# A change to a kernel

A Trainium2 kernel in raw Bass. Each change is traced through the code before it is run; then its result is given, and at the end why.

## The inputs

From the reference program:

~~~python
D_MODEL = 2048
BATCH = 1
SEQ = 512
DEPTH = 2
N_MIXERS = 4
MIX_WIDTH = D_MODEL
GROUP_WIDTH = MIX_WIDTH // N_MIXERS
HEAD_DIM = 128
N_HEADS = GROUP_WIDTH // HEAD_DIM
GLA_DK = HEAD_DIM // 2
GLA_DV = HEAD_DIM
GLA_RANK = 16
GLA_GATE_NORM = 16.0
GLA_CHUNK = 64
SWA_KV_HEADS = N_HEADS // 2
SWA_WINDOW = 128
DIFF_DQK = HEAD_DIM // 2
DIFF_BLOCK = 128
GDN_CONV = 4
GDN_CHUNK = 64
NORM_EPS = 1e-6
PROJ_SIZES = (
    N_HEADS * GLA_DK, N_HEADS * GLA_DK, N_HEADS * GLA_DV, GLA_RANK, GROUP_WIDTH,
    N_HEADS * HEAD_DIM, SWA_KV_HEADS * HEAD_DIM, SWA_KV_HEADS * HEAD_DIM, GROUP_WIDTH,
    N_HEADS * 2 * DIFF_DQK, N_HEADS * 2 * DIFF_DQK, N_HEADS * HEAD_DIM, GROUP_WIDTH,
    3 * GROUP_WIDTH, N_HEADS, N_HEADS, GROUP_WIDTH,
)
PROJ_WIDTH = 7192
kernel_name = "hybrid_parallel_heads_gla_swa_diff_gdn"
_drawn_inputs = setup_inputs
def setup_inputs(seed: int = 0) -> dict:
    key = jax.random.key(seed)
    ks = jax.random.split(key, 20)
    f32 = jnp.float32
    nrm = lambda k, shape: jax.random.normal(k, shape, f32)
    dt = jnp.exp(jax.random.uniform(ks[17], (DEPTH, N_HEADS), f32) * (math.log(0.1) - math.log(0.001)) + math.log(0.001))
    return {
        'x': nrm(ks[0], (BATCH, SEQ, D_MODEL)),
        'norm_g': 1.0 + 0.02 * nrm(ks[1], (DEPTH, D_MODEL)),
        'w_in': nrm(ks[2], (DEPTH, D_MODEL, PROJ_WIDTH)) * D_MODEL ** -0.5,
        'w_out': nrm(ks[3], (DEPTH, MIX_WIDTH, D_MODEL)) * MIX_WIDTH ** -0.5,
        'gla_w_lr2': nrm(ks[4], (DEPTH, GLA_RANK, N_HEADS * GLA_DK)) * GLA_RANK ** -0.5,
        'gla_b_lr2': 0.1 * nrm(ks[5], (DEPTH, N_HEADS * GLA_DK)),
        'gla_norm_g': 1.0 + 0.02 * nrm(ks[6], (DEPTH, GLA_DV)),
        'swa_q_norm_g': 1.0 + 0.02 * nrm(ks[7], (DEPTH, HEAD_DIM)),
        'swa_k_norm_g': 1.0 + 0.02 * nrm(ks[8], (DEPTH, HEAD_DIM)),
        'swa_sinks': nrm(ks[9], (DEPTH, N_HEADS)),
        'diff_q_norm_g': 1.0 + 0.02 * nrm(ks[10], (DEPTH, DIFF_DQK)),
        'diff_k_norm_g': 1.0 + 0.02 * nrm(ks[11], (DEPTH, DIFF_DQK)),
        'diff_lambda': 0.1 * nrm(ks[12], (DEPTH, 4, DIFF_DQK)),
        'diff_subln_g': 1.0 + 0.02 * nrm(ks[13], (DEPTH, HEAD_DIM)),
        'gdn_conv_w': nrm(ks[14], (DEPTH, GDN_CONV, 3 * GROUP_WIDTH)) * GDN_CONV ** -0.5,
        'gdn_A_log': jnp.log(jax.random.uniform(ks[15], (DEPTH, N_HEADS), f32, 1.0, 16.0)),
        'gdn_dt_bias': dt + jnp.log(-jnp.expm1(-dt)),
        'gdn_norm_g': 1.0 + 0.02 * nrm(ks[16], (DEPTH, HEAD_DIM)),
    }
def setup_inputs(seed=0):
    import zlib
    import numpy as np
    out = dict(_drawn_inputs(seed))
    spreads = {}
    factors = {'gla_b_lr2': 3.2,
     'gla_norm_g': 6.782,
     'swa_q_norm_g': 8.0,
     'swa_k_norm_g': 8.0,
     'diff_q_norm_g': 8.0,
     'diff_k_norm_g': 8.0,
     'diff_lambda': 4.35,
     'diff_subln_g': 8.0,
     'gdn_norm_g': 7.168,
     'swa_sinks': 64.0}
    for name, (base, spread) in spreads.items():
        noise = np.random.default_rng([zlib.crc32(name.encode()), seed]).standard_normal(out[name].shape)
        drawn = base * np.exp(spread * noise) if base else spread * noise
        out[name] = __import__('jax').numpy.asarray(drawn.astype(out[name].dtype))
    for name, factor in factors.items():
        out[name] = (out[name] * factor).astype(out[name].dtype)
    return out
~~~

## The kernel

This version passes the check below. Parts that the changes do not touch are left out, as marked.

~~~python
import math
from contextlib import ExitStack
import concourse.bass as bass
import numpy as np
from concourse import mybir
F32 = mybir.dt.float32
F32R = mybir.dt.float32r
U8 = mybir.dt.uint8
ALU = mybir.AluOpType
ACT = mybir.ActivationFunctionType
AX = mybir.AxisListType
P = 128
DEPTH, SEQ, D_MODEL = 2, 512, 2048
TILES = SEQ // P
KT = D_MODEL // P
GW = 512
HEADS, HD, DK = 4, 128, 64
CH = 64
# ... lines 19 to 25 left out
CHUNKS = ["dq", "dk", "dv", "dz", "bz", "az", "aq", "av", "bq", "bkv", "cq", "ck", "cv", "cz"]
GATES = ("dz", "az", "bz", "cz")
OUT_GROUPS = [3, 0, 1, 2]
IN_KTS = len(CHUNKS) * KT
OUT_KTS = TILES * 3 * HEADS
LAST_KTS = TILES * HEADS
LAYER_KTS = IN_KTS + OUT_KTS + LAST_KTS
PAIRS = LAYER_KTS // 2
RAW, HI, RING = 3, 3, 4
FIRST_HI = KT // 2
NSM = RANK + 2 * HEADS
SM = 32
SMALL_ROWS = P - 8
SLOT = dict(dq=4, dk=5, dv=8, dz=3, bz=4, az=5, aq=6, av=7, bq=11, bkv=9, cq=3, ck=11, cv=12, cz=5)
Y_TURNED = dict(dz=10, az=13)
QT_SLOT = 8
FIRST_SLOT, SLOTS = 3, 11
# ... lines 43 to 50 stand in the diff
NPR = 14 + 4 * DK
BLK = 32
SEEN = P + BLK
GAP = 9
class Steps:
    def __init__(self, sem, steps, before=0):
        self.sem, self.steps, self.before = sem, steps, before
        self.place = {s: i + 1 for i, s in enumerate(steps)}
# ... lines 59 to 73 left out
T = range(TILES)
# ... lines 75 to 98 left out
def gdn_dve():
    y = "y0 y1 y2 y3".split()
    out = ["0.kn", "1.kn"] + [f"{t}.dx{h}" for t in (0, 1) for h in H]
    for u in TWOS:
# ... lines 103 to 108 left out
        out += [f"u{u}.{x}{i}" for i in SUBST for x in ("row", "part", "sum")]
# ... lines 110 to 199 left out
def hybrid_trunk(nc, x, wstream, wsmall, pcol, prow, wlr, cf, masks, out, rows, hops):
    ctx = ExitStack()
    with ctx:
        def sb(name, shape, dt=F32):
            return ctx.enter_context(nc.sbuf_tensor(name, shape, dt))
        def sem(name):
            return ctx.enter_context(nc.semaphore(name))
        slots = sb("slots", [P, SLOTS, TILES, GW])
        actT_hi = sb("actT_hi", [P, KT, SEQ], F32R)
        actT_lo = sb("actT_lo", [P, KT, SEQ], F32R)
        w_raw = sb("w_raw", [P, RAW, 2, GW])
        w_hi = sb("w_hi", [P, HI, 2, GW], F32R)
        w_lo = sb("w_lo", [P, RING, GW], F32R)
        ws = sb("ws", [P, KT * SM])
        halves = sb("halves", [P, 2 * GW + P], F32R)
        zeros = sb("zeros", [P, 1])
        general = sb("general", [P, 2, GW])
        cf_sb = sb("cf_sb", [P, cf.shape[1]])
        mask_sb = sb("mask_sb", [P, masks.shape[1] + P], U8)
        pcol_all = sb("pcol_all", [P, DEPTH, NPC])
        prow_all = sb("prow_all", [P, DEPTH, 12])
        neg_lam = sb("neg_lam", [P, DEPTH])
# ... lines 222 to 234 left out
        xT = slots[:, XSLOT - FIRST_SLOT:XSLOT - FIRST_SLOT + 4].rearrange("p a b c -> p (a b) c")
        sq = slots[:, 11 - FIRST_SLOT:13 - FIRST_SLOT].rearrange("p a b c -> p (a b) c")
        sumsq = slot(10)[:, 0]
        sumsq_hi, sumsq_lo, ones_r = halves[:, 0:GW], halves[:, GW:2 * GW], halves[:, 2 * GW:]
# ... lines 239 to 253 left out
        def heads(ap):
            return ap.unsqueeze(1).broadcast_to([P, HEADS, 128])
        def cols(ap, n=128, parts=P):
            return ap.unsqueeze(2).broadcast_to([parts, ap.shape[1], n])
        acc = [ctx.enter_context(nc.psum_tensor(f"acc{i}", [P, GW], F32)) for i in range(4)]
# ... lines 259 to 264 stand in the diff
        U["QN"] = U["EI"] + (gen[1], unit(9, 1))
        U["SQ"] = slot(13)[:, 2:4].rearrange("p a (h c) -> p (a h) c", h=HEADS)
        two_tt = slot(13)[:, 0:2].rearrange("p a (h c) -> p (a h) c", h=HEADS)
        X2 = slot(13)[:, 2].rearrange("p (n r c) -> p n r c", n=4, r=2)
        X2_by_r = slot(13)[:, 2].rearrange("p (n r c) -> p r n c", n=4, r=2)
# ... lines 270 to 272 left out
        row_blk, part_blk = (mix[2 + i][:, 0:8 * BLK].rearrange("p (n c) -> p n c", n=8) for i in range(2))
# ... lines 274 to 277 left out
        end_y7 = mix[1][:, 0:256].rearrange("p (h c) -> p h c", h=HEADS)
        end_pt = mix[1][:, 256:512].rearrange("p (h c) -> p h c", h=HEADS)
# ... lines 280 to 286 left out
        V = dict(G=s12[:, 128:640].rearrange("p (m c) -> p m c", m=2), EB=s12[:, 640:896],
                 ENB=s13[:, 512:768], EBT=s12[:, 0:128].rearrange("p (j q c) -> p j q c", j=2, q=2),
                 QD=s13[:, 0:256], KI=s13[:, 256:512],
                 GH=halves[:, 0:GW].rearrange("p (m c) -> p m c", m=2),
                 GL=halves[:, GW:2 * GW].rearrange("p (m c) -> p m c", m=2), UPTO=halves[:, 2 * GW:],
                 QKT=(s12[:, 1536:2048], s12[:, 1024:1536]), GATE=unit(13, 3), SQO=gen[1], AT=gen[0],
# ... lines 293 to 297 left out
        W = dict(QT=slot(QT_SLOT), KT=s6[:, 0:1024].rearrange("p (g n) -> p g n", g=2), GATE=unit(6, 3),
# ... lines 299 to 304 left out
        Z = dict(S=((f10[0], f10[1]), (f10[2], f10[3])), WT=(unit(4, 0), unit(4, 1)), OS=unit(4, 2), SQO=unit(4, 3),
                 WTS=slot(4)[:, 0:2].rearrange("p a (n c) -> p (a n) c", c=P),
                 LONG_WTS=slot(9).rearrange("p a (n c) -> p (a n) c", c=P), LONG_S=(slot(10), slot(8)),
                 YT=s13[:, GW:4 * GW].rearrange("p (h n) -> p h n", h=HEADS),
# ... lines 309 to 311 left out
        sa, sb2, sc, sd, se = (stat[:, 32 + 4 * i:36 + 4 * i] for i in range(5))
        cden = stat[:, 52:60]
        lam_exp = stat[:, 88:88 + 2 * DEPTH]
        rsb_q, rsb_k = stat[:, 64:80], stat[:, 80:88]
        lam_sums = stat[:, 52:52 + 2 * DEPTH]
# ... lines 317 to 323 stand in the diff
        dve_passed, pe_passed = sem("dve_passed"), sem("pe_passed")
        hi_in = [sem(f"hi_in{i}") for i in range(HI)]
        hi_made, half_made = sem("hi_made"), sem("half_made")
        w_ready = sem("w_ready")
        ws_ready = sem("ws_ready")
# ... lines 329 to 331 left out
        kt_done = sem("kt_done")
        acc_ready, acc_free = sem("acc_ready"), sem("acc_free")
        xres_in, xout = [sem(f"xres_in{n}") for n in T], sem("xout")
# ... lines 335 to 337 left out
        N_ACC = len(CHUNKS) + 2 * TILES
        def kt_value(l, kt):
            return l * LAYER_KTS + (RING + kt + 1)
        def acc_free_value(l, q, b):
            return l * (4 * N_ACC) + (4 * q + b + 1)
        def acc_free_after(l, q, b):
            return l * (4 * N_ACC) + (4 * q + b + 5)
        def wait_acc(eng, l, q, b, last_kt):
            if b < 3:
                eng.wait_ge(acc_ready, l * (3 * N_ACC) + (3 * q + b + 1))
            else:
                eng.wait_ge(kt_done, kt_value(l, last_kt))
        def lay(prefix, *parts):
            return [f"{prefix}{p}" for p in parts]
        X_ACT = Steps(sem("x_act"), names("hi", range(4)) + names("sq", range(4)) +
                      [f"{s}{k}" for k in range(4, KT) for s in ("hi", "sq")])
        X_DVE = Steps(sem("x_dve"), [f"lo{k}" for k in range(6)] + ["pair0", "lo6", "g0"] + [f"lo{k}" for k in range(7, 10)] +
                      ["pair1", "four1", "g1", "lo10", "lo11"] + ["pair2"] + [f"lo{k}" for k in range(12, 16)] +
# ... lines 356 to 364 left out
        S_DVE = Steps(sem("setup_dve"), ["smT", "xr", "turned", "ba", "b1", "beta", "nbeta", "av", "sp",
# ... lines 366 to 391 left out
        def _(sp):
            def x_in(n):
                k = X_PIECES[n]
                k = slice(k.start, k.stop)
                sp.dma_start(xT[:, k], x.rearrange("(k p) n -> p k n", p=P)[:, k]).then_inc(xin[n], 16)
            def weights(i):
                if i >= RAW:
                    sp.wait_ge(w_ready, 2 * (i - RAW) + 2)
# ... lines 400 to 413 stand in the diff
                        weights(l * PAIRS + i)
                    if l == 0 and i in (RAW, RAW + 2):
                        x_in(EARLY_X + (i - RAW) // 2)
                    if i == RAW + 2:
                        sp.wait_ge(ws_ready, l + 1)
                        if l:
# ... lines 420 to 425 stand in the diff
            pool.memset(zeros[:, :], 0.0).then_inc(zeros_done, 1)
            def masks():
                pool.wait_ge(masks_in, 16)
                pool.wait_ge(consts_in, 16)
                pool.tensor_copy(mask_sb[:, 0:masks_n], slot(3).rearrange("p a b -> p (a b)")[:, 0:masks_n]) \
                    .then_inc(masks_done, 1)
                pool.tensor_copy(m_upto, upto).then_inc(masks_done, 1)
            def small_weights(l):
# ... lines 434 to 436 left out
                pool.tensor_tensor(each, each, pcol_all[:, l, 0:KT].unsqueeze(2).broadcast_to([P, KT, SM]), ALU.mult) \
                    .then_inc(ws_ready, 1)
            def high_halves(g):
                if g >= HI:
                    pool.wait_ge(kt_done, RING + 2 * (g - HI) + 2)
                pool.dma_start(w_hi[:, g % HI].rearrange("p a n -> p (a n)"),
                               wstream[g:g + 1].rearrange("a p n -> p (a n)")).then_inc(hi_in[g % HI], 16)
            for l in range(DEPTH):
                for i in range(PAIRS):
# ... lines 446 to 450 left out
                    follows = FIRST_HI <= g + 1 < DEPTH * PAIRS
                    dense_only = i < KT // 2 or i >= PAIRS - LAST_KTS // 2
# ... lines 453 to 455 left out
                    if g >= FIRST_HI:
                        pool.wait_ge(hi_in[g % HI], len(range(FIRST_HI + (g - FIRST_HI) % HI, g + 1, HI)) * 16)
                    for k in range(2):
                        n = 2 * g + k
                        if n < 2:
                            continue
                        if n == 2:
                            pool.wait_ge(w_ready, 2)
                        if g < FIRST_HI:
                            pool.wait_ge(hi_made, n + 1)
                        pool.wait_ge(kt_done, n + 1)
                        pool.tensor_tensor(w_lo[:, n % RING], w_raw[:, g % RAW, k], w_hi[:, g % HI, k].bitcast(F32),
                                           ALU.subtract).then_inc(w_ready, 1)
# ... lines 469 to 471 left out
        def _(pe):
            pe.sem_inc(kt_done, RING)
            pe.wait_ge(ones_done, 1)
            for _ in range(4):
                nc.tensor.matmul(mix[3][:, 0:256], smT[:, 0:P], smT[:, 0:256], start=True, stop=True)
# ... lines 477 to 483 stand in the diff
                pe.wait_ge(X_ACT.sem, X_ACT.at(0, f"hi{n}"))
                if n == 0:
                    pe.wait_ge(half_made, 1)
                for b in range(4):
                    if b == (2 if n == 0 else 0):
                        pe.wait_ge(hi_made, n + 1)
                    nc.tensor.matmul(acc[b][:, :], hi[:, cs[b]], actT_hi[:, n], start=(n == 0), stop=False)
                pe.wait_ge(X_DVE.sem, X_DVE.at(0, f"lo{n}"))
                for b in range(4):
                    nc.tensor.matmul(acc[b][:, :], hi[:, cs[b]], actT_lo[:, n], start=False, stop=False)
                pe.wait_ge(w_ready, n + 1)
                for b in range(4):
# ... lines 496 to 506 stand in the diff
                        ahead(k)
                    hi, lo = w_hi[:, n // 2 % HI, n % 2], w_lo[:, n % RING]
                    pe.wait_ge(w_ready, l * LAYER_KTS + (kt0 + k + 1))
                    for b in range(4):
                        if k == 0:
                            pe.wait_ge(acc_free, acc_free_value(l, q, b))
                        c = slice(b * P, b * P + P)
                        a = act_kt + k
                        if turned:
                            terms = [(hi[:, c], actT_hi[:, a]), (hi[:, c], actT_lo[:, a]), (lo[:, c], actT_hi[:, a])]
# ... lines 517 to 524 stand in the diff
                            last.then_inc(acc_ready, 1)
                        if mixer and b % 2 and k >= skip:
                            n = 2 * (k - skip) + b // 2 + 1
# ... lines 528 to 533 stand in the diff
                        pass
            def gate_products(l, u):
                pe.wait_ge(wlr_in, l * 16 + 16)
                for m in (2 * u, 2 * u + 1):
                    last = nc.tensor.matmul(raw_gates[u][:, m % 2], smT[:, m * P:m * P + P],
                                            wlr_sb[:, :], start=True, stop=True)
                last.then_inc(A_PE.sem, A_PE.one(f"p{u}.u"))
            def gdn(l):
                q, k, v = (slot(CONV[c]) for c in ("dq", "dk", "dv"))
                def quarters():
                    for x in range(2):
                        for g in range(2):
                            for j in range(2):
                                for r in range(2):
                                    n = 2 * x + g
                                    yield (x, n, 2 * g + r, slice(CH * j, CH * j + CH), j, slice(CH * r, CH * r + CH), r,
                                           slice(CH * n, CH * n + CH))
# ... lines 551 to 556 left out
                def products(t, bank, lhsT, rhs, step):
                    for h in H:
                        last = nc.tensor.matmul(mh[bank][:, h], lhsT[:, h], rhs[:, h], start=True, stop=True)
# ... lines 560 to 791 left out
                        last = nc.tensor.transpose(mh[2][:, h], Z["S"][h // 2][0][:, 256 * (h % 2):256 * (h % 2) + P],
                                                   ident)
# ... lines 794 to 834 left out
            def x_sums(l):
# ... lines 836 to 838 left out
                nc.tensor.matmul(mix[1][:, :], ones_r, sumsq_hi, start=True, stop=False)
                nc.tensor.matmul(mix[1][:, :], ones_r, sumsq_lo, start=False, stop=True) \
# ... lines 841 to 846 left out
            for l in range(DEPTH):
                def h_ready(k, l=l):
                    if l or k:
                        pe.wait_ge(X_DVE.sem, X_DVE.at(l, f"lo{k}"))
                project(l, 0, 0, KT, 0, turned=True, ahead=h_ready)
# ... lines 852 to 855 left out
                for k in range(0, KT, 4):
                    for i in range(4):
                        rows = slice(SM * i, SM * i + SM)
                        last = nc.tensor.matmul(mix[0][rows, :], ws[:, (k + i) * SM:(k + i) * SM + SM], xT[:, k + i],
                                                start=(k == 0), stop=(k + 4 == KT))
                last.then_inc(S_PE.sem, S_PE.one("small"))
                project(l, 1, KT, KT, 0, turned=True)
                project(l, 2, 2 * KT, KT, 0, turned=True)
                delta = gdn(l)
                project(l, 3, 3 * KT, KT, 0, mixer=delta, stages=GDN_STAGES["dz"], skip=8,
                        last_of=False)
                for t in T:
                    project(l, 4 + t, (4 + t) * KT, KT, 0, mixer=delta, stages=GDN_STAGES[CHUNKS[4 + t]],
                            last_of=t == TILES - 1)
                for t in T:
                    project(l, 8 + t, (8 + t) * KT, KT, 0, mixer=gla(l, t), stages=7, skip=1, spread=0.87)
                for i in range(2):
# ... lines 873 to 875 left out
                    project(l, 12 + i, (12 + i) * KT, KT, 0, mixer=both(), stages=(13, 13)[i], skip=(2, 0)[i],
                            spread=(0.95, 0.85)[i])
                for n in T:
# ... lines 879 to 882 left out
                            pe.wait_ge(S_DVE.sem, S_DVE.at(l, f"ylo{k}"))
                    project(l, 14 + n, IN_KTS + 12 * n, 12, 0, turned=True, ahead=y_ready, mixer=dif(l, TILES - 1 - n),
                            stages=(LONG_STAGES[3], LONG_STAGES[2], 9, 8)[n], skip=(2 if n == 0 else 0),
                            spread=(1.0, 0.8, 0.85, 0.6)[n])
                for n in T:
# ... lines 888 to 894 stand in the diff
            act.sem_inc(xout, 1)
            def take_out(l, c, banks=range(4)):
                q = CHUNKS.index(c)
                for b in banks:
                    wait_acc(act, l, q, b, q * KT + KT - 1)
                    r = xr_half[:, b:b + 1] if c in GATES else xr[:, b, 0:1]
                    nc.scalar.activation(slot(SLOT[c])[:, b], acc[b][:, :], ACT.Copy, scale=r) \
                        .then_inc(acc_free, 1)
# ... lines 903 to 907 left out
            def x_high(l, k):
                if l:
                    n, b = k // 4, k % 4
                    act.wait_ge(acc_free, acc_free_after(l - 1, 18 + n, b))
                    if k >= 12:
                        act.wait_ge(kt_done, kt_value(l - 1, LAYER_KTS - 1))
                elif k in [p.start for p in X_PIECES]:
                    act.wait_ge(xin[[p.start for p in X_PIECES].index(k)], 16)
                nc.scalar.activation(actT_hi[:, k], xT[:, k], ACT.Copy, scale=pcv(l, PC["norm"] + k)) \
                    .then_inc(X_ACT.sem, X_ACT.one(f"hi{k}"))
            def x_square(l, k):
                if k >= 8 and k % 4 == 0:
                    act.wait_ge(X_DVE.sem, X_DVE.at(l, f"g{k//4-2}"))
                nc.scalar.activation(sq[:, k % 8], xT[:, k], ACT.Square).then_inc(X_ACT.sem, X_ACT.one(f"sq{k}"))
            def x_split(l, k):
                x_high(l, k)
                for m in {0: (), 1: (), 2: (), 3: range(4)}.get(k, (k,)):
                    x_square(l, m)
            def x_scale(l):
                s = lambda step: (S_ACT.sem, S_ACT.one(step))
                act.wait_ge(S_PE.sem, S_PE.at(l, "rsum"))
                nc.scalar.activation(rrow, mix[1][:, :], ACT.Ln, bias=eps_t[:, :], scale=1.0 / D_MODEL) \
                    .then_inc(*s("lnr"))
# ... lines 931 to 936 stand in the diff
            def w_hi_first(g):
                if g:
                    act.wait_ge(raw_in[g % RAW], g // RAW * 16 + 16)
                if g >= HI:
                    act.wait_ge(kt_done, RING + 2 * (g - HI) + 2)
                for k in range(2):
# ... lines 943 to 958 stand in the diff
                        act.dma_start(prow_all[:, l], prow[l, 0:12].partition_broadcast(P)).then_inc(params_in, 16)
                        act.dma_start(slot(3)[:, 2 + l, 0:NPR], prow[l].partition_broadcast(P)).then_inc(params_in, 16)
                if k == 12:
                    act.dma_start(cf_sb[:, :], cf).then_inc(consts_in, 16)
                if k == KT - 1:
                    act.dma_start(slot(3).rearrange("p a b -> p (a b)")[:, 0:masks_n], masks).then_inc(masks_in, 16)
            for l in range(DEPTH):
                act.dma_start(wlr_sb[:, :], wlr[l:l + 1].rearrange("a r n -> (a r) n")).then_inc(wlr_in, 16)
                x_scale(l)
                def conv_gate(c):
# ... lines 969 to 971 left out
                    for b in range(4):
                        act.wait_ge(acc_free, acc_free_after(l, q, b))
                        nc.scalar.activation(slot(CONV[c])[:, b], slot(SLOT[c])[:, b], ACT.Copy,
# ... lines 975 to 983 left out
                if l == 0:
                    act.wait_ge(lam_steps, 2 * DEPTH)
                    nc.scalar.activation(lam_exp, lam_sums, ACT.Exp).then_inc(lam_act, 1)
                act.wait_ge(S_DVE.sem, S_DVE.at(l, "ba"))
                nc.scalar.activation(xr_half[:, :], xr[:, :, 0], ACT.Copy, scale=0.5) \
# ... lines 989 to 1008 left out
                nc.scalar.activation(glog[:, :, :].rearrange("p t h -> p (t h)"), logs[:, 0], ACT.Copy) \
# ... lines 1010 to 1022 left out
                def gdn():
# ... lines 1024 to 1040 left out
                    for u in TWOS:
# ... lines 1042 to 1046 left out
                        for t in (a, b):
                            x = t % 2
                            w(D_DVE, f"{t}.nt3")
                            for i in range(P // BLK):
                                r = slice(BLK * i, BLK * i + BLK)
# ... lines 1052 to 1057 left out
                        for i in range(GAP):
                            yield
                            if u == 0 and i < TILES:
                                if i == 0:
                                    act.wait_ge(acc_free, acc_free_after(l, CHUNKS.index("dz"), 3))
# ... lines 1063 to 1073 left out
                        nc.scalar.activation(Y2, y_out, ACT.Copy).then_inc(*s(f"u{u}.y"))
                        for i in range(P // BLK):
                            r = slice(BLK * i, BLK * i + BLK)
                            nc.scalar.activation(two_tt[r, :, r], Y_blk[r], ACT.Copy).then_inc(*s(f"u{u}.td{i}"))
# ... lines 1078 to 1087 left out
                        for x in range(2):
                            nc.scalar.activation(two_tt[0:CH, 4 * x:4 * x + 4, CH:P], end_pt[CH * x:CH * x + CH],
                                                 ACT.Copy).then_inc(*s(f"u{u}.pt{x}"))
# ... lines 1091 to 1135 left out
                for t in T:
# ... lines 1137 to 1176 left out
                    if CHUNKS[8 + t] == "bq":
                        act.wait_ge(acc_free, acc_free_after(l, CHUNKS.index("bq"), 3))
# ... lines 1179 to 1181 left out
                    if CHUNKS[8 + t] == "cq":
                        act.wait_ge(acc_free, acc_free_after(l, CHUNKS.index("cq"), 3))
# ... lines 1184 to 1189 left out
                    if CHUNKS[8 + t] == "bkv":
                        act.wait_ge(acc_free, acc_free_after(l, CHUNKS.index("bkv"), 3))
# ... lines 1192 to 1195 left out
                def y_hi(k):
                    act.wait_ge(kt_done, kt_value(l, IN_KTS - KT + k))
# ... lines 1198 to 1234 left out
                act.wait_ge(acc_free, acc_free_after(l, CHUNKS.index("ck"), 3))
# ... lines 1236 to 1238 left out
                for t in T:
# ... lines 1240 to 1252 left out
                    for i, p in enumerate(TURNED):
# ... lines 1254 to 1262 left out
                    if t == 0:
                        w(B_PE, "pt0")
                        nc.scalar.activation(W["PT"][:, 0:2, 0:P],
                                             mix[0][:, :].rearrange("p (h c) -> p h c", h=2)[:, :, 0:P], ACT.Copy) \
# ... lines 1267 to 1278 left out
                if l:
                    act.wait_ge(xout, l * (16 * TILES) + 1)
                def residual(n):
                    k = slice(4 * n, 4 * n + 4)
                    act.dma_start(xT[:, k], (out if l else x).rearrange("(k p) n -> p k n", p=P)[:, k]) \
# ... lines 1284 to 1296 left out
                for t in back:
# ... lines 1298 to 1322 left out
                    if t == 0:
                        w(C_PE, "t")
                        nc.scalar.activation(Z["WTS"][:, 0:HEADS], mh[2], ACT.Copy).then_inc(*s("wT"))
                        act.wait_ge(CZ_DVE.sem, CZ_DVE.at(l, "t1"))
                        nc.scalar.activation(actT_hi[:, 3 * HEADS:KT, P:SEQ], Z["YT"], ACT.Copy,
# ... lines 1328 to 1336 left out
                act.wait_ge(S_PE.sem, S_PE.at(l, "yT"))
                nc.scalar.activation(actT_hi[:, 3 * HEADS:KT, 0:P], mh[0], ACT.Copy, scale=pcv(l, PC["y"] + 3 * HEADS)) \
                    .then_inc(S_ACT.sem, S_ACT.one("yhiB"))
                o = out.rearrange("(k p) n -> p k n", p=P)
                for n in T:
# ... lines 1342 to 1355 stand in the diff
                dve.sem_inc(dve_passed, 1)
            dve.memset(eps_t[:, :], EPS)
            dve.memset(smT[:, :], 1.0).then_inc(ones_done, 1)
            def lambda_sums():
                dve.wait_ge(params_in, 16 * 2 * DEPTH)
                for l in range(DEPTH):
# ... lines 1362 to 1367 left out
            def lambdas():
# ... lines 1369 to 1371 left out
                dve.wait_ge(lam_steps, 2 * DEPTH + 1)
                dve.tensor_tensor(neg_lam[:, :], neg_lam[:, :], slot(3)[:, 2:2 + DEPTH, PR["linit"]], ALU.subtract) \
# ... lines 1374 to 1379 left out
                dve.tensor_tensor(yc, yc, slot(3)[:, 2:2 + DEPTH, PR["one_less"]:PR["one_less"] + 1]
                                  .broadcast_to([P, DEPTH, 4]), ALU.mult).then_inc(lam_steps, 1)
                dve.wait_ge(lam_steps, 2 * DEPTH + 5)
            def x_lo(l, k):
                dve.wait_ge(X_ACT.sem, X_ACT.at(l, f"hi{k}"))
                dve.scalar_tensor_tensor(actT_lo[:, k], xT[:, k], pcv(l, PC["norm"] + k),
                                         actT_hi[:, k].bitcast(F32), ALU.mult, ALU.subtract) \
# ... lines 1387 to 1395 stand in the diff
                a = 4 * (n % 2)
                dve.wait_ge(X_ACT.sem, X_ACT.at(l, f"sq{4*n+3}"))
                dve.tensor_tensor(sq[:, a:a + 2], sq[:, a:a + 2], sq[:, a + 2:a + 4], ALU.add) \
                    .then_inc(X_DVE.sem, X_DVE.one(f"pair{n}"))
            def x_total(l, n):
# ... lines 1401 to 1403 left out
                if n:
                    dve.tensor_tensor(sq[:, a], sq[:, a], sq[:, a + 1], ALU.add).then_inc(*s("four"))
                    dve.wait_ge(X_DVE.sem, X_DVE.at(l, f"four{n}"))
                    dve.tensor_tensor(sumsq, sumsq, sq[:, a], ALU.add).then_inc(*s("g"))
                else:
                    dve.tensor_tensor(sumsq, sq[:, a], sq[:, a + 1], ALU.add).then_inc(*s("g"))
            def gate(St, l, t, Zs, tmp):
# ... lines 1411 to 1413 left out
                dve.scalar_tensor_tensor(Zs, tmp, 1.0, Zs, ALU.add, ALU.mult).then_inc(St.sem, St.one(f"{t}.g3"))
# ... lines 1415 to 1432 left out
            for l in range(DEPTH):
# ... lines 1434 to 1449 left out
                def turned_out(c):
                    q = CHUNKS.index(c)
                    for b in range(4):
                        wait_acc(dve, l, q, b, q * KT + KT - 1)
                        dve.tensor_tensor(slot(SLOT[c])[:, b], acc[b][:, :], rrow, ALU.mult).then_inc(acc_free, 1)
# ... lines 1455 to 1458 left out
                dve.tensor_tensor(smT[0:SMALL_ROWS, :], mix[0][0:SMALL_ROWS, :], rrow[0:SMALL_ROWS, :], ALU.mult).then_inc(*si("smT"))
                by_block = lambda ap: ap.rearrange("p (t r c) -> p t r c", t=TILES, c=BLK)
                for r in range(P // BLK):
                    rs_ = slice(BLK * r, BLK * r + BLK)
# ... lines 1463 to 1469 left out
                last.then_inc(*si("turned"))
                sw("turned")
                dve.reduce_sum(small[:, :, :], rows_of[:, :, :, RANK:RANK + 2 * HEADS].rearrange("p g t c -> p t c g"),
                               AX.X).then_inc(*si("ba"))
                def taps(c, b):
# ... lines 1475 to 1477 left out
                    dve.wait_ge(acc_free, acc_free_after(l, q, b))
                    dve.wait_ge(CONV_ACT.sem, CONV_ACT.at(l, f"{c}{b}t3"))
                    for i, prev in ((2, None), (1, "t2"), (0, "t1")):
# ... lines 1481 to 1483 left out
                        dve.scalar_tensor_tensor(dst[:, d:], src[:, 0:SEQ - d], tap[i], dst[:, d:],
                                                 ALU.mult, ALU.add).then_inc(CONV_DVE.sem, CONV_DVE.one(f"{c}{b}t{i}"))
# ... lines 1486 to 1515 left out
                dve.tensor_scalar(beta[:, :, :], beta[:, :, :], 1.0, None, ALU.add).then_inc(*si("b1"))
# ... lines 1517 to 1521 left out
                dve.tensor_tensor(av, av, prow_all[:, l, PR["dtb"]:PR["dtb"] + 4].unsqueeze(1)
                                  .broadcast_to([P, TILES, HEADS]), ALU.add).then_inc(*si("av"))
# ... lines 1524 to 1529 left out
                dve.scalar_tensor_tensor(glog[:, :, :], av, 0.0, t16, ALU.max, ALU.add).then_inc(*si("sp"))
# ... lines 1531 to 1541 left out
                if l:
                    dve.wait_ge(xout, l * (16 * TILES) + 1)
# ... lines 1544 to 1556 left out
                dve.tensor_tensor_scan(logs_row, ones[0:TILES * HEADS, :], by_head[0:TILES * HEADS], 0.0,
                                       ALU.mult, ALU.add).then_inc(*si("LT"))
                sw("LT")
                dve.tensor_scalar(after_row, logs_row, whole, -1.0, ALU.subtract, ALU.mult).then_inc(*si("after"))
# ... lines 1561 to 1636 left out
                def new_state(t):
                    gw(D_PE, f"{t}.s")
                    if t:
                        for h in H:
                            dve.scalar_tensor_tensor(U["S"][:, h], U["S"][:, h], decs[:, 2, t, h:h + 1], mh[1][:, h],
                                                     ALU.mult, ALU.add).then_inc(*gi(f"{t}.{('s0', 's1', 's2', 's')[h]}"))
                    else:
                        dve.tensor_copy(U["S"], mh[1]).then_inc(*gi(f"{t}.s"))
                def outputs(t):
                    gw(D_PE, f"{t}.o")
                    if t:
                        gw(D_DVE, f"{t}.qs")
                        dve.tensor_tensor(U["QS"][t % 2], mh[0], U["QS"][t % 2], ALU.add).then_inc(*gi(f"{t}.o"))
                    else:
                        dve.tensor_copy(U["QS"][0], mh[0]).then_inc(*gi(f"{t}.o"))
                def block_inverse(u):
# ... lines 1653 to 1659 left out
                    for i in SUBST:
# ... lines 1661 to 1665 left out
                        dve.tensor_tensor(part_blk[:, :, 0:n], row_blk[:, :, 0:n],
                                          N_blk[:, :, i:i + 1].broadcast_to([P, 8, n]), ALU.mult) \
                            .then_inc(*gi(f"u{u}.part{i}"))
# ... lines 1669 to 1739 left out
                dve.memset(V["S"][:, 0], 0.0).then_inc(A_DVE.sem, A_DVE.one("zero_s"))
# ... lines 1741 to 1819 left out
                for t in T:
# ... lines 1821 to 1824 left out
                    if t == 0:
                        dve.wait_ge(acc_free, acc_free_after(l, CHUNKS.index("av"), 3))
# ... lines 1827 to 1830 left out
                    turned = V["QKT"][t % 2].rearrange("p (n c) -> p n c", n=4)
                    for r in QUADS:
                        for c in QUADS:
                            rows, cs = slice(BLK * r, BLK * r + BLK), slice(BLK * c, BLK * c + BLK)
                            dve.transpose(turned[cs, :, rows], both[rows, :, cs]).then_inc(*s(f"qk{r}{c}"))
                    grown = V["EB"].rearrange("p (q c) -> p q c", q=2)
                    for j in range(2):
                        for c in QUADS:
                            rows, cs = slice(CH * j + BLK, CH * j + CH), slice(BLK * c, BLK * c + BLK)
                            dve.transpose(V["EBT"][cs, j], grown[rows, :, cs]).then_inc(*s(f"d{j}{c}"))
# ... lines 1841 to 1849 left out
                    for j in range(2 if t < TILES - 1 else 1):
# ... lines 1851 to 1853 left out
                        dve.tensor_tensor(new, mh[j][:, 0:2], old, ALU.add).then_inc(*s(f"u{j}"))
# ... lines 1855 to 1883 left out
                def y_lo(k):
# ... lines 1885 to 1887 left out
                    dve.scalar_tensor_tensor(actT_lo[:, k], src, pcv(l, PC["y"] + k),
                                             actT_hi[:, k].bitcast(F32), ALU.mult, ALU.subtract) \
# ... lines 1890 to 1899 left out
                def turn_c(t, pieces):
                    for p in pieces:
# ... lines 1902 to 1912 left out
                for t in T:
# ... lines 1914 to 1919 left out
                    for h in H:
                        w(B_PE, f"s{h//2}")
                        dve.scalar_tensor_tensor(W["SB"][:, h, 0:n], win[:, 256 - n:256], -SLOPES_B[h],
                                                 mix[2 + h // 2][:, 256 * (h % 2):256 * (h % 2) + n],
                                                 ALU.mult, ALU.add).then_inc(*s(f"b{h}"))
# ... lines 1925 to 1935 left out
                    dve.tensor_tensor(sd, sb2, prow_all[:, l, PR["sink"]:PR["sink"] + 4], ALU.add).then_inc(*s("es"))
# ... lines 1937 to 1944 left out
                    dve.tensor_tensor(se, sc, sd, ALU.add).then_inc(*s("den"))
# ... lines 1946 to 1948 left out
                    if t:
                        turned = banks[:, 0:2].rearrange("p b (h c) -> p (b h) c", h=2)[:, :, 0:P]
                        dve.tensor_tensor(W["PT"][:, :, 0:P], turned, heads(after_all), ALU.mult).then_inc(*s("PTp"))
                        dve.tensor_tensor(W["PT"][:, :, P:2 * P], turned, heads(upto_all), ALU.mult).then_inc(*s("PTo"))
                    else:
                        dve.tensor_copy(W["PT"][:, 2:4, 0:P],
                                        mix[1][:, :].rearrange("p (h c) -> p h c", h=2)[:, :, 0:P]).then_inc(*s("PT1"))
# ... lines 1956 to 1967 left out
                def turn_cz(t):
                    dve.wait_ge(C_DVE.sem, C_DVE.at(l, f"{t}.y3"))
                    src = slot(SLOT["cz"])[:, t].rearrange("p (h c) -> p h c", h=HEADS)
                    for r in range(P // BLK):
                        for f in range(P // BLK):
                            rs_, fs = slice(BLK * r, BLK * r + BLK), slice(BLK * f, BLK * f + BLK)
# ... lines 1974 to 1976 left out
                def y_lo_c(part, src, toks):
                    dve.wait_ge(S_ACT.sem, S_ACT.at(l, f"yhi{part}"))
                    hi, lo = (a[:, 3 * HEADS:KT, toks] for a in (actT_hi, actT_lo))
                    dve.scalar_tensor_tensor(lo, src, pcv(l, PC["y"] + 3 * HEADS), hi.bitcast(F32), ALU.mult,
# ... lines 1981 to 1986 stand in the diff
                turn_bz(TILES - 1, range(P // BLK))
                for k in range(HEADS, 3 * HEADS):
                    y_lo(k)
                dve.wait_ge(hop_out, 32 * TILES * (l + 1))
# ... lines 1991 to 2001 left out
                for t in back:
# ... lines 2003 to 2005 left out
                    def pair_max(g):
                        w(C_PE, f"s{g}")
                        for i in range(2):
                            h = 2 * g + i
                            for m in range(2):
                                dve.scalar_tensor_tensor(Z["S"][g][m][:, 256 * i:256 * i + n],
                                                         dist[:, 384 - P * t:384 - P * t + n], -SLOPES_C[h],
                                                         mix[2 * g + m][:, 256 * i:256 * i + n], ALU.mult, ALU.add) \
# ... lines 2014 to 2018 left out
                    def pair_weights(g):
# ... lines 2020 to 2026 left out
                        for i in range(2):
                            h, c = 2 * g + i, slice(256 * i, 256 * i + n)
                            dve.scalar_tensor_tensor(Z["S"][g][0][:, c], Z["S"][g][1][:, c], stat[:, 24 + h:25 + h],
                                                     Z["S"][g][0][:, c], ALU.mult, ALU.add).then_inc(*s(f"w{h}"))
                    def turn_weights():
# ... lines 2032 to 2038 left out
                        for r in range(P // BLK):
                            for f in range(P // BLK):
                                rs_, fs = slice(BLK * r, BLK * r + BLK), slice(BLK * f, BLK * f + BLK)
# ... lines 2042 to 2056 left out
                    def long_weights(h):
# ... lines 2058 to 2066 left out
                        dve.scalar_tensor_tensor(S[0], S[1], stat[:, 24 + h:25 + h], S[0],
                                                 ALU.mult, ALU.add).then_inc(*s(f"w{h}"))
                    for h in H if t >= TWO_HEADS else ():
                        S = [a[:, h] for a in Z["LONG_S"]]
                        w(C_PE, f"s{h}")
                        for m in range(2):
                            dve.scalar_tensor_tensor(S[m][:, 0:n], dist[:, 384 - P * t:384 - P * t + n], -SLOPES_C[h],
                                                     mix[2 * (h % 2) + m][:, 0:n], ALU.mult, ALU.add) \
# ... lines 2075 to 2127 left out
def kernel(**inputs):
# ... lines 2129 to 2131 left out
    L = DEPTH
# ... lines 2133 to 2138 left out
    wstream = np.ascontiguousarray(ws).reshape(L * PAIRS, P, 2 * GW)
# ... lines 2140 to 2180 left out
~~~

## The check

Each version is built for the chip and then run in the instruction-level simulator with its race detector on. The run must end, and the outputs must be finite and agree with the reference within bounds. A version can fail by a data race, a semaphore race, a deadlock, NaN or inf, wrong values, a read of memory that it has not written, or a refusal by the build. The simulator fills memory that was never written with NaN and refuses most reads of bytes that still belong to an earlier tile.

## Change 1, to the kernel above

~~~diff
--- before.py
+++ after.py
@@ -43,8 +43,8 @@
 GDN_STAGES = dict(dz=4, bz=10, az=10, aq=9, av=9)
 CONV = dict(dq=10, dk=11, dv=12)
 XSLOT = 6
-X_PIECES = [range(0, 1), range(1, 2), range(2, 4), range(4, 6), range(6, 8), range(8, 12), range(12, 16)]
-EARLY_X = 5
+X_PIECES = [range(0, 1), range(1, 2), range(2, 3), range(3, 4), range(4, 6), range(6, 8), range(8, 12), range(12, 16)]
+EARLY_X = 6
 PC = dict(norm=0, y=16, gq_b=32, gk_b=33, gq_c=34, gk_c=35, conv=36)
 NPC = 36 + 12 * 4
 PR = dict(sink=0, alog=4, dtb=8, lam=12, linit=12 + 4 * DK, one_less=13 + 4 * DK)
@@ -259,6 +259,7 @@
         banks = ctx.enter_context(nc.psum_tensor("mix", [P, 4, GW], F32))
         mix = [banks[:, i] for i in range(4)]
         mh = [m.rearrange("p (h c) -> p h c", h=HEADS) for m in mix]
+        last_half = mix[0][:, 0:256]
         U = dict(S=unit(8, 0), W=unit(8, 1), R=(unit(8, 3), unit(7, 3)), QS=(unit(8, 2), gen[1]),
                  KE=(unit(9, 0), unit(9, 1)), QK=(unit(9, 2), unit(9, 3)), NT=(unit(7, 0), unit(7, 1)),
                  EX=(unit(6, 0), unit(6, 1)), EI=(unit(6, 2), unit(6, 3)), TT=(unit(13, 0), unit(13, 1)))
@@ -317,7 +318,7 @@
         norm_in = sem("norm_in")
         consts_in, params_in = sem("consts_in"), sem("params_in")
         xin = [sem(f"xin{n}") for n in range(len(X_PIECES))]
-        first_raw_in = sem("first_raw_in")
+        first_raw_in, half_raw_in = sem("first_raw_in"), sem("half_raw_in")
         raw_in = [sem(f"raw_in{i}") for i in range(RAW)]
         zeros_done, ones_done, masks_done = sem("zeros_done"), sem("ones_done"), sem("masks_done")
         wlr_in, masks_in = sem("wlr_in"), sem("masks_in")
@@ -400,14 +401,17 @@
                 sp.dma_start(w_raw[:, i % RAW].rearrange("p a n -> p (a n)"),
                              wstream[i:i + 1].rearrange("a p n -> p (a n)")).then_inc(raw_in[i % RAW], 16)
             x_in(0)
-            sp.dma_start(w_raw[:, 0, 0], wstream[0][:, 0:GW]).then_inc(first_raw_in, 16)
+            sp.dma_start(w_raw[:, 0, 0, 0:256], wstream[0][:, 0:256]).then_inc(half_raw_in, 16)
             sp.dma_start(w_raw[:, 0, 1], wstream[0][:, GW:2 * GW]).then_inc(raw_in[0], 16)
             x_in(1)
+            sp.wait_ge(xin[0], 16)
+            x_in(2)
             weights(1)
-            x_in(2)
+            x_in(3)
+            sp.wait_ge(xin[1], 16)
             weights(2)
-            x_in(3)
             x_in(4)
+            x_in(5)
             for l in range(DEPTH):
                 for i in range(PAIRS):
                     if l * PAIRS + i >= RAW:
@@ -420,6 +424,9 @@
                             sp.wait_ge(S_PE.sem, S_PE.at(l - 1, "small"))
                             sp.wait_ge(Q_ACT.sem, Q_ACT.at(l - 1, f"q{TILES-1}"))
                         sp.dma_start(ws[:, :], wsmall[l:l + 1].rearrange("a p n -> p (a n)")).then_inc(ws_in, 16)
+            sp.wait_ge(acc_free, acc_free_after(DEPTH - 1, N_ACC - 1, 3) + 1)
+            sp.dma_start(out.rearrange("(k p) n -> p k n", p=P)[:, KT - 1, 256:GW], xT[:, KT - 1, 256:GW]) \
+                .then_inc(xout, 16)
         @block.gpsimd
         def _(pool):
             pool.sem_inc(ws_ready, 1)
@@ -477,7 +484,7 @@
             def plain():
                 pe.sem_inc(pe_passed, 1)
             def first_tiles(n):
-                hi, lo = w_hi[:, 0, n], w_lo[:, n]
+                hi, lo = w_hi[:, n // 2, n % 2], w_lo[:, n]
                 cs = [slice(b * P, b * P + P) for b in range(4)]
                 if n == 0:
                     pe.wait_ge(acc_free, acc_free_value(0, 0, 3))
@@ -496,11 +503,15 @@
                     last = nc.tensor.matmul(acc[b][:, :], lo[:, cs[b]], actT_hi[:, n], start=False, stop=False)
                 last.then_inc(kt_done, 1)
             def project(l, q, kt0, kts, act_kt, turned=False, ahead=None, mixer=None, stages=1, skip=0,
-                        spread=1.0, last_of=True):
+                        spread=1.0, last_of=True, by_bank=False):
+                def pieces(b):
+                    if by_bank and b == 3:
+                        return (acc[3][:, 0:256], slice(0, 256)), (last_half, slice(256, GW))
+                    return ((acc[b][:, :], slice(0, GW)),)
                 slots_n, given = int(spread * 2 * (kts - skip)), 0
-                for k in range(kts):
+                for k in range(kts - 2 if by_bank else kts):
                     n = l * LAYER_KTS + kt0 + k
-                    if n < 2:
+                    if n < 4:
                         first_tiles(n)
                         continue
                     if ahead:
@@ -517,8 +528,9 @@
                         else:
                             terms = [(actT_hi[:, a, c], hi), (actT_hi[:, a, c], lo), (actT_lo[:, a, c], hi)]
                         for i, (lhsT, rhs) in enumerate(terms):
-                            last = nc.tensor.matmul(acc[b][:, :], lhsT, rhs, start=(k == 0 and i == 0),
-                                                    stop=(k == kts - 1 and i == 2))
+                            for bank, cs in pieces(b):
+                                last = nc.tensor.matmul(bank, lhsT, rhs[:, cs], start=(k == 0 and i == 0),
+                                                        stop=(k == kts - 1 and i == 2))
                         if b == 3:
                             last.then_inc(kt_done, 1)
                         elif k == kts - 1:
@@ -528,6 +540,20 @@
                             while given * slots_n < n * stages and given < stages:
                                 next(mixer, None)
                                 given += 1
+                if by_bank:
+                    n = l * LAYER_KTS + kt0 + kts - 2
+                    pe.wait_ge(w_ready, n + 2)
+                    for b in range(4):
+                        c = slice(b * P, b * P + P)
+                        for bank, cs in pieces(b):
+                            for k in range(2):
+                                hi, lo, a = w_hi[:, n // 2 % HI, k], w_lo[:, (n + k) % RING], act_kt + kts - 2 + k
+                                for i, (w, y) in enumerate(((hi, actT_hi), (hi, actT_lo), (lo, actT_hi))):
+                                    last = nc.tensor.matmul(bank, w[:, c], y[:, a, cs], start=False,
+                                                            stop=(k == 1 and i == 2))
+                            if b < 3 or cs.start == 0:
+                                last.then_inc(acc_ready, 1)
+                    last.then_inc(kt_done, 2)
                 assert not mixer or given == stages
                 if mixer and last_of:
                     for _ in mixer:
@@ -888,7 +914,8 @@
                     def c_ready(k, n=n, l=l):
                         if n == 0 and k == 0:
                             pe.wait_ge(S_DVE.sem, S_DVE.at(l, "yloB"))
-                    project(l, 18 + n, IN_KTS + OUT_KTS + 4 * n, 4, 12, turned=True, ahead=c_ready)
+                    project(l, 18 + n, IN_KTS + OUT_KTS + 4 * n, 4, 12, turned=True, ahead=c_ready,
+                            by_bank=(l == DEPTH - 1 and n == TILES - 1))
         @block.scalar
         def _(act):
             act.sem_inc(acc_free, 4)
@@ -931,6 +958,7 @@
                 act.wait_ge(S_ACT.sem, S_ACT.at(l, "lnr"))
                 nc.scalar.activation(rrow, rrow, ACT.Exp, scale=-0.5).then_inc(*s("rrow"))
             act.dma_start(pcol_all[:, :, :], pcol.rearrange("l p n -> p l n")).then_inc(norm_in, 16)
+            act.dma_start(w_raw[:, 0, 0, 256:GW], wstream[0][:, 256:GW]).then_inc(first_raw_in, 16)
             act.wait_ge(zeros_done, 1)
             nc.scalar.activation(stat[:, 95:96], zeros[:, :], ACT.Copy)
             act.wait_ge(norm_in, 16)
@@ -943,16 +971,15 @@
                     if g == 0:
                         act.wait_ge((first_raw_in, raw_in[0])[k], 16)
                     if g == k == 0:
-                        nc.scalar.activation(w_hi[:, 0, 0, 0:256], w_raw[:, 0, 0, 0:256], ACT.Copy).then_inc(half_made, 1)
                         nc.scalar.activation(w_hi[:, 0, 0, 256:], w_raw[:, 0, 0, 256:], ACT.Copy).then_inc(hi_made, 1)
                         continue
                     nc.scalar.activation(w_hi[:, g % HI, k], w_raw[:, g % RAW, k], ACT.Copy).then_inc(hi_made, 1)
             for k in range(KT):
-                if k == 0:
-                    x_split(0, 0)
+                if k in (0, 2):
+                    x_split(0, k)
                 if k % 2 == 0:
                     w_hi_first(k // 2)
-                if k:
+                if k not in (0, 2):
                     x_split(0, k)
                 if k == 9:
                     for l in range(DEPTH):
@@ -1342,14 +1369,15 @@
                     if l == DEPTH - 1 and n == TILES - 1:
                         for b in range(4):
                             act.wait_ge(acc_free, acc_free_after(l, 18 + n, b))
-                            act.dma_start(o[:, 4 * n + b], xT[:, 4 * n + b]).then_inc(xout, 16)
+                            cs = slice(0, 256 if b == 3 else GW)
+                            act.dma_start(o[:, 4 * n + b, cs], xT[:, 4 * n + b, cs]).then_inc(xout, 16)
                     else:
                         act.wait_ge(acc_free, acc_free_after(l, 18 + n, 3))
                         act.dma_start(o[:, 4 * n:4 * n + 4], xT[:, 4 * n:4 * n + 4]).then_inc(xout, 16)
                     if l + 1 < DEPTH:
                         for k in range(4 * n, 4 * n + 4):
                             x_split(l + 1, k)
-            act.wait_ge(xout, 16 * (TILES * DEPTH + 3) + 1)
+            act.wait_ge(xout, 16 * (TILES * DEPTH + 4) + 1)
         @block.vector
         def _(dve):
             def plain():
@@ -1387,9 +1415,14 @@
                     .then_inc(X_DVE.sem, X_DVE.one(f"lo{k}"))
             def x_low_halves(l, ks):
                 for k in ks:
+                    if l == k == 0:
+                        dve.wait_ge(half_raw_in, 16)
+                        dve.tensor_copy(w_hi[:, 0, 0, 0:256], w_raw[:, 0, 0, 0:256]).then_inc(half_made, 1)
                     x_lo(l, k)
                     if l == 0 and k < 2:
                         dve.wait_ge(hi_made, k + 1)
+                        if k == 0:
+                            dve.wait_ge(half_made, 1)
                         dve.tensor_tensor(w_lo[:, k], w_raw[:, 0, k], w_hi[:, 0, k].bitcast(F32), ALU.subtract) \
                             .then_inc(w_ready, 1)
             def x_pairs(l, n):
@@ -1981,6 +2014,14 @@
                                              ALU.subtract).then_inc(*si(f"ylo{part}"))
                 def add(q, n, last_kt):
                     for b in range(4):
+                        if l == DEPTH - 1 and q == N_ACC - 1 and b == 3:
+                            dve.wait_ge(acc_ready, DEPTH * 3 * N_ACC + 1)
+                            xs = xT[:, 4 * n + b, 0:256]
+                            dve.tensor_tensor(xs, acc[b][:, 0:256], xs, ALU.add).then_inc(acc_free, 1)
+                            wait_acc(dve, l, q, b, last_kt)
+                            xs = xT[:, 4 * n + b, 256:GW]
+                            dve.tensor_tensor(xs, last_half, xs, ALU.add).then_inc(acc_free, 1)
+                            continue
                         wait_acc(dve, l, q, b, last_kt)
                         xs = xT[:, 4 * n + b]
                         dve.tensor_tensor(xs, acc[b][:, :], xs, ALU.add).then_inc(acc_free, 1)
~~~

### Trace

1. Hunks in order.
 - `X_PIECES` goes from 7 to 8 entries, `EARLY_X` from 5 to 6; `xin` grows with it.
 - `last_half = mix[0][:, 0:256]` names PSUM already allocated.
 - New semaphore `half_raw_in`.
 - SP start: the first weight tile is loaded by halves, with waits on `xin[0]` and `xin[1]`.
 - SP tail: waits on `acc_free`, then stores columns 256:512 of x tile 15, incrementing `xout`.
 - `first_tiles` serves n < 4 and indexes `w_hi[:, n // 2, n % 2]`.
 - `project` gains `by_bank`, `pieces` and a closing block (acc, mix[0], `acc_ready`, `kt_done`).
 - The last projection passes `by_bank`.
 - ACT: DMA of the second half tile; the copy of the first half is removed; x tile 2 is split before `w_hi_first(1)`; the final stores and the last `xout` wait change.
 - DVE: copies the first half; `add` splits the last bank.

2. X pieces. Starts are 0, 1, 2, 3, 4, 6, 8, 12. SP issues `x_in(0)` to `x_in(5)` in its prologue. In the loop, `x_in(EARLY_X + (i - RAW) // 2)` gives 6 at i = 3 and 7 at i = 5, so all eight are loaded once. `x_high` takes its index from the same list. Could the new SP waits block? `xin[0]` and `xin[1]` are raised by DMAs already issued, and nothing those DMAs need comes later. Closed.

3. First weight tile. Three loads cover pair 0: SP columns 0:256 (`half_raw_in`), ACT 256:512 (`first_raw_in`), SP the second tile (`raw_in[0]`). The ACT load is issued before ACT's first printed wait in that stretch.
 ACT, for g = k = 0, waits `first_raw_in` >= 16, writes `w_hi[:, 0, 0, 256:]` and makes `hi_made` 1. DVE waits `half_raw_in`, writes 0:256 and raises `half_made`. The writers touch disjoint columns.
 PE at n = 0 waits `half_made` 1 before b = 0 and 1 (columns 0:256), and `hi_made` 1 at b = 2.
 Does DVE's subtraction read all 512 columns safely? It waits `hi_made` 1, which follows ACT's `first_raw_in` wait, and `half_made` 1, which orders it after its own copy. The Trainium skill says in-order issue on VectorE does not make a same-engine read after write safe; the added `dve.wait_ge(half_made, 1)` supplies that order.

4. Reuse of these buffers. `weights(3)` rewrites `w_raw` slot 0 after `w_ready` >= 2, which DVE raises only after both subtractions, hence after both copies. `w_hi_first(3)` waits `kt_done` >= 4 + 0 + 2 = 6, so tiles 0 and 1 are multiplied; that needed `w_ready` 2. Closed.

5. ACT's reordered start. The order is hi0, pair 0, hi1, hi2, pair 1, hi3, then sq0 to sq3. `X_ACT` lists hi0..hi3 and then sq0..sq3, so step numbers agree. At k = 2 ACT waits `xin[2]`, whose DMA SP issues after `xin[0]` lands; it then waits `raw_in[1]` at 16, from `weights(1)` just after. No cycle.

6. `first_tiles` for n = 2 and 3. `w_hi[:, 1, 0]` and `w_hi[:, 1, 1]` equal the general index 2 // 2 % 3 = 1. `w_lo[:, n]` equals n % RING for n < 4. It waits X_ACT hi n, `hi_made` n + 1, X_DVE lo n and `w_ready` n + 1. Does Pool depend on these tiles? For n = 3 it waits `hi_made` 4 and `kt_done` 4, the latter already given by `sem_inc(kt_done, RING)`. `start` is only at n = 0, and each tile raises `kt_done` by 1, as in the general path. The skipped `ahead(k)` waits only X_DVE lo k, which `first_tiles` waits itself.

7. `pieces` outside `by_bank` yields the full bank and `rhs[:, 0:512]`; every rhs is 512 wide. Unchanged.

8. Last projection: l = 1, n = 3, q = 21. IN_KTS = 224, OUT_KTS = 48, LAST_KTS = 16, LAYER_KTS = 288. The loop runs k = 0 and 1 (tiles 572, 573). For b = 3 it writes `acc[3][:, 0:256]` and `last_half` with activation columns 256:512. Each begins with `start` in its own bank, so by the Trainium skill's zero-region rule neither clears the other.
 The block has n = 288 + 224 + 48 + 12 + 2 = 574, an even number, so pair 287 holds 574 and 575 at k = 0, 1. It waits `w_ready` 576, and `w_lo` indices are 574 % 4 and 575 % 4.
 Can Pool make 575 before PE raises `kt_done` again? It needs `kt_done` 576, meaning 4 + 572, so tiles 0 to 571 finished. Yes. Its high-half load for pair 287 needs 4 + 2 * 284 + 2 = 574, also earlier.
 Every bank gets terms hi*hi, hi*lo, lo*hi for both tiles, with `start=False`: the same sum.

9. Is mix[0] free when the pieces first write it? The last printed use is `yhiB`, which reads mh[0] after `yT`. `y_lo_c` on DVE waits `yhi{part}`, and PE waits `yloB` at n = 0, k = 0 of this group, long before n = 3. Whether DVE's `yloB` reads mh[0] as its source is in a left-out line, but that same wait covers it. Next-layer normalisation sums use mix[1], and this is the last layer.

10. Counts. N_ACC = 14 + 8 = 22. Before this projection `acc_ready` stands at 66 + 63 = 129; b = 0, 1, 2 bring 130, 131, 132, and the first piece of b = 3 brings 133. DVE waits 2 * 3 * 22 + 1 = 133. The condition `b < 3 or cs.start == 0` gives one increment to each.
 `last.then_inc(kt_done, 2)` lands on the final `last_half` matmul: 4 + 574 + 2 = 580, and `kt_value(1, 287)` = 288 + 4 + 288 = 580. Is an amount of 2 legal there? The Trainium skill's overview gives compute semaphores an increment of 1. It does not say how the build treats a larger amount on a matmul, so this stays a small build risk, not a shown fault.

11. Overlap at the end. DVE reads acc[3] at 133 while PE writes mix[0], a different bank. The Trainium skill states matmuls complete in program order, so 133 covers every acc[3] write. `last_half` is read only after 580. Each add has one PSUM input and one SBUF input, so it is legal on VectorE.

12. Stores. DVE raises `acc_free` once per half. `acc_free_after(1, 21, 3)` = 88 + 84 + 3 + 5 = 180, reached after 4 + 176 increments: the first half. ACT then stores columns 0:256 of tile 15. SP waits 181, the second half, and stores 256:512. KT - 1 = 15 = 4 * 3 + 3.
 `xout`: 1 + 64 from layer 0, then 48 + 64 + 16 = 128 from layer 1, total 193. The final wait is 16 * (8 + 4) + 1 = 193. The layer-1 waits at 65 are long past when SP increments, so no other DMA can fill them.

13. Weighing. The riskiest new access is the reuse of mix[0] as a fifth accumulator; `pe.wait_ge(S_DVE.sem, S_DVE.at(l, "yloB"))` closes it. The start sequence and the counts 133, 580, 181 and 193 all agree. What remains is the matmul increment of 2, where a build refusal is possible but not supported by a printed line. The forecast is a pass.

Verdict before the run: it passes the check (chance of passing: 86 in 100).

### Result

The version passed the check. It also gave the right result on a Trainium2 chip.

## Why change 1 passed

A near version failed with a data race:

~~~text
PsumBankConflict: PSUM bank conflict (core 0): DVE READ(acc3) and the earlier PE WRITE(acc3) both use PSUM bank 3, partitions 0-31, and nothing orders them: the earlier instruction is PE instruction #7939 and engine DVE is only synchronized with PE instructions through #7936.
Prior Instruction I-11912 :  PE Matmult out=[dt.float32@acc3_set+256:[[512, 128], [1, 256]]] in=[dt.float32r@actT_hi_set+7936:[[8192, 128], [1, 256]], dt.float32r@w_lo_set+1920:[[2048, 128], [1, 128]]] start_tensor_calc=False stop_tensor_calc=True tile_size=(128, 128) tile_position=(0, 0)  update:S[kt_done]++1
[cut]
~~~

From that version to this one:

~~~diff
--- before.py
+++ after.py
@@ -260,4 +260,5 @@
         mix = [banks[:, i] for i in range(4)]
         mh = [m.rearrange("p (h c) -> p h c", h=HEADS) for m in mix]
+        last_half = mix[0][:, 0:256]
         U = dict(S=unit(8, 0), W=unit(8, 1), R=(unit(8, 3), unit(7, 3)), QS=(unit(8, 2), gen[1]),
                  KE=(unit(9, 0), unit(9, 1)), QK=(unit(9, 2), unit(9, 3)), NT=(unit(7, 0), unit(7, 1)),
@@ -504,4 +505,8 @@
             def project(l, q, kt0, kts, act_kt, turned=False, ahead=None, mixer=None, stages=1, skip=0,
                         spread=1.0, last_of=True, by_bank=False):
+                def pieces(b):
+                    if by_bank and b == 3:
+                        return (acc[3][:, 0:256], slice(0, 256)), (last_half, slice(256, GW))
+                    return ((acc[b][:, :], slice(0, GW)),)
                 slots_n, given = int(spread * 2 * (kts - skip)), 0
                 for k in range(kts - 2 if by_bank else kts):
@@ -524,6 +529,7 @@
                             terms = [(actT_hi[:, a, c], hi), (actT_hi[:, a, c], lo), (actT_lo[:, a, c], hi)]
                         for i, (lhsT, rhs) in enumerate(terms):
-                            last = nc.tensor.matmul(acc[b][:, :], lhsT, rhs, start=(k == 0 and i == 0),
-                                                    stop=(k == kts - 1 and i == 2))
+                            for bank, cs in pieces(b):
+                                last = nc.tensor.matmul(bank, lhsT, rhs[:, cs], start=(k == 0 and i == 0),
+                                                        stop=(k == kts - 1 and i == 2))
                         if b == 3:
                             last.then_inc(kt_done, 1)
@@ -537,24 +543,16 @@
                 if by_bank:
                     n = l * LAYER_KTS + kt0 + kts - 2
-                    if ahead:
-                        ahead(kts - 2)
-                        ahead(kts - 1)
                     pe.wait_ge(w_ready, n + 2)
                     for b in range(4):
                         c = slice(b * P, b * P + P)
-                        for k in (kts - 2, kts - 1):
-                            hi, lo = w_hi[:, n // 2 % HI, k % 2], w_lo[:, (n + k - kts + 2) % RING]
-                            a = act_kt + k
-                            for part in range(2) if b == 3 and k == kts - 1 else (None,):
-                                cs = slice(0, GW) if part is None else slice(256 * part, 256 * part + 256)
+                        for bank, cs in pieces(b):
+                            for k in range(2):
+                                hi, lo, a = w_hi[:, n // 2 % HI, k], w_lo[:, (n + k) % RING], act_kt + kts - 2 + k
                                 for i, (w, y) in enumerate(((hi, actT_hi), (hi, actT_lo), (lo, actT_hi))):
-                                    last = nc.tensor.matmul(acc[b][:, cs], w[:, c], y[:, a, cs], start=False,
-                                                            stop=(k == kts - 1 and i == 2 and part != 0))
-                                if part == 0:
-                                    last.then_inc(acc_ready, 1)
-                            if b == 3:
-                                last.then_inc(kt_done, 1)
-                        if b < 3:
-                            last.then_inc(acc_ready, 1)
+                                    last = nc.tensor.matmul(bank, w[:, c], y[:, a, cs], start=False,
+                                                            stop=(k == 1 and i == 2))
+                            if b < 3 or cs.start == 0:
+                                last.then_inc(acc_ready, 1)
+                    last.then_inc(kt_done, 2)
                 assert not mixer or given == stages
                 if mixer and last_of:
@@ -2023,5 +2021,5 @@
                             wait_acc(dve, l, q, b, last_kt)
                             xs = xT[:, 4 * n + b, 256:GW]
-                            dve.tensor_tensor(xs, acc[b][:, 256:GW], xs, ALU.add).then_inc(acc_free, 1)
+                            dve.tensor_tensor(xs, last_half, xs, ALU.add).then_inc(acc_free, 1)
                             continue
                         wait_acc(dve, l, q, b, last_kt)
~~~

It holds because the last output bank is split across two PSUM banks. The easiest break was DVE reading the finished half while PE still accumulates the other half. The line that keeps it right is `return (acc[3][:, 0:256], slice(0, 256)), (last_half, slice(256, GW))`, with `last_half = mix[0][:, 0:256]`. DVE waits `acc_ready` 133, raised by the last `acc[3]` matmul. After that PE writes only `mix[0]`, and DVE reads `last_half` only after `kt_done` 580.

The near version kept both halves in acc[3]. It raised `acc_ready` after `part == 0` and then wrote `acc[3][:, cs]` for columns 256:512. The message names that pair: a PE write at `acc3_set+256` carrying `kt_done`, and a DVE read of acc3, both in bank 3, with DVE synchronised three PE instructions short (#7936 against #7939). Those three are the `part` 1 terms. The columns are disjoint, but the rule is by bank and quadrant, not by address; it is stated in the Trainium skill's PSUM page and by the message. On the chip such an overlap raises `PSUM_COLLISION`; the near version on a chip is not run.

The trace in hindsight. The forecast was right. Step 11 decided it: "a different bank", with 133 covering acc[3] and 580 covering `last_half`. Recounted: 129 + 4 = 133; 4 + 574 + 2 = 580; 4 + 176 = 180, then 181; 1 + 64 + 128 = 193. The result settles step 10's doubt: the build accepts `last.then_inc(kt_done, 2)`, and the chip run was right. Step 9 rested partly on left-out lines for the source of `yloB` and other uses of mix[0]; the clean run found no conflict there.

To carry over. When a consumer is let in on part of a PSUM tile while TensorE still writes the rest, check that the two parts lie in different banks (or quadrants); disjoint columns of one bank still collide.
